# Adaptive-norm transformer block with mLSTM, two attention types and gated feed-forward

A Trainium2 kernel in Tile, and a series of changes to it. Each change is traced through the code, then its result is given.

The kernel runs one hybrid block over 512 rows of width 1024: an adaptive norm, projections, two mLSTM pairs, six softmax-attention pairs, an output projection and a gated feed-forward. In the projections and the feed-forward each fp32 operand is split into an F32R high part and a remainder, and three matmuls into one PSUM bank form a product. The projection groups are unrolled into `steps`; a step prefetches weights `PRE` steps ahead, runs the attention work that `at` holds for slot `j - FIRST`, and issues its matmuls in two halves. Tiles share slots by tag: 26 for `act`, and 4 `g`, 2 `s` and 2 `t` banks in PSUM. The scheduler derives the waits for data from the reads and writes in code order, so the order of the Python calls decides which write a read sees.

## The inputs

The reference program's inputs, by name, type and shape:

~~~text
x: float32 [1, 512, 1024]
c: float32 [1, 1024]
w_ada: float32 [1, 1024, 6144]
b_ada: float32 [1, 6144]
norm1_g: float32 [1, 1024]
norm2_g: float32 [1, 1024]
w_in: float32 [1, 1024, 3342]
fox_f_bias: float32 [1, 6]
fox_q_g: float32 [1, 64]
fox_k_g: float32 [1, 64]
ml_conv_w: float32 [1, 4, 512]
ml_conv_b: float32 [1, 512]
ml_i_bias: float32 [1, 4]
ml_f_bias: float32 [1, 4]
ml_h_g: float32 [1, 256]
moba_q_g: float32 [1, 64]
moba_k_g: float32 [1, 64]
w_out: float32 [1, 1024, 1024]
w_gate_up: float32 [1, 1024, 5632]
w_down: float32 [1, 2816, 1024]
~~~

## The kernel

This version passes the check below.

~~~python
from contextlib import ExitStack
import concourse.bass as bass
import concourse.tile as tile
from concourse import mybir
from concourse.masks import make_identity
from concourse._compat import with_exitstack
F32 = mybir.dt.float32
F32R = mybir.dt.float32r
I32 = mybir.dt.int32
AF = mybir.ActivationFunctionType
ALU = mybir.AluOpType
AX = mybir.AxisListType
PSUM = bass.MemoryType.PSUM
P = 128
SEQ = 512
NT = SEQ // P
D = 1024
NK = D // P
DFF = 2816
NJ = DFF // P
EPS = 1e-6
NPRM = 88
NS = 4
WB = 6
WS = 4
SHK = 6
PRE = 4
FIRST = 13
LAG = 2
ADA0 = 6
OKT = (0, 1, 2, 3, 4, 5)
PTB = 2
SB = 4
BIG = 1e30
FQ, FK, FV, FF = 0, 384, 768, 1152
MQK, MV, MO = 1158, 1670, 1934
BQ, BK, BV = 2190, 2574, 2958
@with_exitstack
def hybrid_block_kernel(
    ctx: ExitStack,
    tc: tile.TileContext,
    x, c, w_ada, b_ada, w_in, ml_h_g, w_out, w_gate_up, w_down, prm, gate_b, alibi, out,
    dbg=None,
):
    nc = tc.nc
    V, S, G, TE, SY = nc.vector, nc.scalar, nc.gpsimd, nc.tensor, nc.sync
    dbg = dbg or {}
    def dump(key, src):
        if key in dbg:
            SY.dma_start(dbg[key], src)
    cp = ctx.enter_context(tc.tile_pool(name="cp", bufs=1))
    ps = ctx.enter_context(tc.tile_pool(name="ps", bufs=1, space=PSUM))
    PSB = {"g": 4, "s": 2, "t": 2}
    def bank(tag, name):
        return ps.tile([P, 512], F32, tag=tag, name=name, bufs=PSB[tag])
    def f32(ap):
        return ap.bitcast(F32)
    ident = cp.tile([P, P], F32, name="ident")
    make_identity(nc, ident)
    ones = cp.tile([P, P], F32, name="ones")
    G.memset(ones, 1.0)
    tri = cp.tile([P, P], F32, name="tri")
    G.memset(tri, 1.0)
    G.affine_select(out=tri, in_=tri, pattern=[[1, P]], compare_op=ALU.is_ge,
                    fill=0.0, base=0, channel_multiplier=-1)
    mask = cp.tile([P, 512], F32, name="mask")
    G.memset(mask, 0.0)
    G.affine_select(out=mask[:, 384:512], in_=mask[:, 384:512], pattern=[[-1, P]],
                    compare_op=ALU.is_ge, fill=BIG, base=0, channel_multiplier=1)
    maskT = cp.tile([P, P], F32, name="maskT")
    G.memset(maskT, 0.0)
    G.affine_select(out=maskT, in_=maskT, pattern=[[1, P]], compare_op=ALU.is_ge,
                    fill=BIG, base=0, channel_multiplier=-1)
    cT = cp.tile([P, 8], F32, name="cT")
    SY.dma_start(cT, c[0].rearrange("(p k) -> p k", k=8))
    prmT = cp.tile([P, NPRM], F32, name="prmT")
    SY.dma_start(prmT, prm)
    gbias = cp.tile([P, 14], F32, name="gbias")
    SY.dma_start(gbias, gate_b.partition_broadcast(P))
    cs = cp.tile([P, 8], F32, name="cs")
    S.activation(cs, cT, AF.Silu)
    b1sc = cp.tile([P, 2, 8], F32, name="b1sc")
    V.tensor_scalar(b1sc[:, 0, :], prmT[:, 8:16], 1.0, None, op0=ALU.add)
    V.tensor_scalar(b1sc[:, 1, :], prmT[:, 32:40], 1.0, None, op0=ALU.add)
    gq8 = cp.tile([P, 2], F32, name="gq8")
    V.tensor_scalar(gq8[:, 0:1], prmT[:, 84:85], -0.125, None, op0=ALU.mult)
    V.tensor_scalar(gq8[:, 1:2], prmT[:, 86:87], -0.125, None, op0=ALU.mult)
    w_ada_v = w_ada[0].rearrange("(p k) n -> p k n", k=8)
    tiny = ctx.enter_context(tc.tile_pool(name="tiny", bufs=2))
    def rsqrt_(y, v, tag):
        shp = list(v.shape)
        sh = tiny.tile(shp, I32, tag=tag + "s", name=tag + "s")
        a = tiny.tile(shp, F32, tag=tag + "a", name=tag + "a")
        b = tiny.tile(shp, F32, tag=tag + "b", name=tag + "b")
        V.tensor_scalar(sh, v.bitcast(I32), 1, None, op0=ALU.logical_shift_right)
        V.tensor_scalar(y.bitcast(I32), sh, -1.0, float(0x5F3759DF), op0=ALU.mult, op1=ALU.add)
        for _ in range(3):
            V.scalar_tensor_tensor(a, y, -0.5, v, op0=ALU.mult, op1=ALU.mult)
            V.tensor_tensor(b, a, y, op=ALU.mult)
            V.scalar_tensor_tensor(y, b, 1.5, y, op0=ALU.add, op1=ALU.mult)
    def mm3(o, ah, al, wh, wl, start, stop):
        TE.matmul(o, ah, wh, start=start, stop=False)
        TE.matmul(o, ah, wl, start=False, stop=False)
        TE.matmul(o, al, wh, start=False, stop=stop)
    g1b = cp.tile([P, D], F32, name="g1b")
    mod2 = cp.tile([P, 2, 8], F32, name="mod2")
    actp = ctx.enter_context(tc.tile_pool(name="actp", bufs=1))
    st = ExitStack()
    def act_tile(name, dt=F32R):
        return actp.tile([P, 512], dt, tag="act", name=name, bufs=26)
    def act_pair(name):
        return act_tile(name + "h"), act_tile(name + "l")
    hnT = [act_pair(f"hn{k}") for k in range(NK)]
    yT = [None] * NK
    qkz = [act_tile(f"qkz{m}", F32) for m in range(4)]
    adp = ctx.enter_context(tc.tile_pool(name="adp", bufs=2))
    wp = ctx.enter_context(tc.tile_pool(name="wp", bufs=WB))
    def wload(src, n, name, lo=None):
        s_ = wp.tile([P, 512], F32, tag="ws", name=name + "s", bufs=WS)
        for a, o in (src if isinstance(src, list) else [(src, 0)]):
            if len(a.shape) == 3:
                w_ = a.shape[1] * a.shape[2]
                SY.dma_start(s_[:, o:o + w_].rearrange("p (a b) -> p a b", a=a.shape[1]), a)
            else:
                SY.dma_start(s_[:, o:o + a.shape[-1]], a)
        h_ = wp.tile([P, 512], F32R, tag="wh", name=name + "h")
        S.activation(h_[:, :n], s_[:, :n], AF.Copy)
        l_ = wp.tile([P, 512], F32R, tag="wl", name=name + "l")
        (lo or V).tensor_tensor(l_[:, :n], s_[:, :n], f32(h_[:, :n]), op=ALU.subtract)
        return h_, l_
    with ExitStack() as s0:
        xp = s0.enter_context(tc.tile_pool(name="xp", bufs=1))
        ap_ = s0.enter_context(tc.tile_pool(name="ap", bufs=2))
        xt = []
        ss = cp.tile([P, NT], F32, name="ss")
        v1 = cp.tile([P, NT], F32, name="v1")
        rs = cp.tile([P, NT], F32, name="rs")
        for t in range(NT):
            xx = xp.tile([P, D], F32, name=f"x{t}")
            SY.dma_start(xx, x[0, t * P:(t + 1) * P, :])
            xt.append(xx)
        for th in (slice(0, 2), slice(2, 4)):
            for t in (th.start, th.start + 1):
                sq = ap_.tile([P, D], F32, tag="sq", name=f"sq{t}")
                S.activation(sq, xt[t], AF.Square, accum_out=ss[:, t:t + 1])
            V.tensor_scalar(v1[:, th], ss[:, th], 1.0 / D, EPS, op0=ALU.mult, op1=ALU.add)
            rsqrt_(rs[:, th], v1[:, th], "n4")
            V.tensor_scalar(xt[th.start], xt[th.start], rs[:, th.start:th.start + 1], None, op0=ALU.mult)
            S.activation(xt[th.start + 1], xt[th.start + 1], AF.Copy, scale=rs[:, th.start + 1:th.start + 2])
        gT = [bank("g", f"gT{m}") for m in range(4)]
        for kc in range(NK):
            asc = ap_.tile([P, 8, P], F32, tag="asc", name=f"asc{kc}", bufs=3)
            SY.dma_start(asc, w_ada_v[:, :, D + kc * P:D + kc * P + P])
            ash = ap_.tile([P, 8, P], F32, tag="ash", name=f"ash{kc}", bufs=3)
            SY.dma_start(ash, w_ada_v[:, :, kc * P:kc * P + P])
            wh, wl = wload(w_in[0, kc * P:(kc + 1) * P, MQK:MQK + 512], 512, f"w0{kc}")
            a1 = ap_.tile([P, P], F32, tag="a1", name=f"a1{kc}")
            a2 = ap_.tile([P, P], F32, tag="a2", name=f"a2{kc}")
            V.tensor_scalar(a1, asc[:, 0, :], cs[:, 0:1], None, op0=ALU.mult)
            for k in range(1, 8):
                V.scalar_tensor_tensor(a1, asc[:, k, :], cs[:, k:k + 1], a1, op0=ALU.mult, op1=ALU.add)
            S.activation(a2, ash[:, 0, :], AF.Copy, scale=cs[:, 0:1])
            for k in range(1, SHK):
                S.activation(ash[:, k, :], ash[:, k, :], AF.Copy, scale=cs[:, k:k + 1])
                G.tensor_tensor(a2, a2, ash[:, k, :], op=ALU.add)
            pc = bank("t", f"pc{kc}")
            TE.matmul(pc[:, 0:1], a1, ones[:, 0:1], start=True, stop=True)
            for k in range(SHK, 8):
                TE.matmul(pc[:, 1:2], ash[:, k, :], cs[:, k:k + 1], start=k == SHK, stop=False)
            TE.matmul(pc[:, 1:2], a2, ones[:, 0:1], start=SHK == 8, stop=True)
            m1 = ap_.tile([P, 2], F32, tag="m1", name=f"m1{kc}")
            V.scalar_tensor_tensor(m1[:, 0:1], pc[:, 0:1], b1sc[:, 0, kc:kc + 1],
                                   prmT[:, 48 + kc:49 + kc], op0=ALU.add, op1=ALU.mult)
            V.tensor_tensor(m1[:, 1:2], pc[:, 1:2], prmT[:, kc:kc + 1], op=ALU.add)
            px = bank("s", f"px{kc}")
            for t in range(NT):
                TE.transpose(px[:, t * P:(t + 1) * P], xt[t][:, kc * P:(kc + 1) * P], ident)
            hf = ap_.tile([P, 512], F32, tag="hf", name=f"hf{kc}")
            S.activation(hf, px, AF.Identity, scale=m1[:, 0:1], bias=m1[:, 1:2])
            hh, hl = hnT[kc]
            S.activation(hh, hf, AF.Copy)
            V.tensor_tensor(hl, hf, f32(hh), op=ALU.subtract)
            for m in range(4):
                ms = slice(m * P, (m + 1) * P)
                TE.matmul(gT[m], wh[:, ms], hh, start=kc == 0, stop=False)
                TE.matmul(gT[m], wh[:, ms], hl, start=False, stop=False)
                TE.matmul(gT[m], wl[:, ms], hh, start=False, stop=kc == NK - 1)
        for m in range(4):
            w3 = prmT[:, 76 + m:77 + m]
            cb = prmT[:, 80 + m:81 + m]
            cy = ap_.tile([P, 512], F32, tag="cy", name=f"cy{m}")
            S.activation(cy, gT[m], AF.Identity, scale=w3, bias=cb)
            for d in (1, 2, 3):
                wt = prmT[:, 64 + 4 * (3 - d) + m:65 + 4 * (3 - d) + m]
                V.scalar_tensor_tensor(cy[:, d:512], gT[m][:, 0:512 - d], wt, cy[:, d:512],
                                       op0=ALU.mult, op1=ALU.add)
            S.activation(qkz[m], cy, AF.Silu)
    for m in range(4):
        dump(f"qkz{m}", qkz[m])
    hp = st.enter_context(tc.tile_pool(name="hp", bufs=1, reuse_waits="tile"))
    steps = []
    def add_group(name, kts, srcf, n, lhs, after):
        box = {}
        def load(kt):
            box["w", kt] = wload(srcf(kt), n, f"{name}w{kt}", G if kt % 2 else V)
        def half(kt, hb):
            if kt == kts[0]:
                for t in (2 * hb, 2 * hb + 1):
                    box[t] = bank("g", f"{name}{t}")
            wh, wl = box["w", kt]
            ah, al = lhs(kt)
            for t in (2 * hb, 2 * hb + 1):
                tsl = slice(t * P, (t + 1) * P)
                mm3(box[t][:, :n], ah[:, tsl], al[:, tsl], wh[:, :n], wl[:, :n],
                    kt == kts[0], kt == kts[-1])
            if kt == kts[-1] and hb == 1:
                after([box[t] for t in range(NT)])
        for kt in kts:
            steps.append((lambda kt=kt: load(kt), lambda hb, kt=kt: half(kt, hb)))
    KTS = list(range(NK))
    def hn(kt):
        return hnT[kt]
    Vm = [hp.tile([P, NT, 2, 130], F32R, tag="V", name=f"Vm{i}", bufs=4) for i in range(2)]
    for i in range(2):
        G.memset(f32(Vm[i][:, :, :, 128:130]), 1.0)
    gt = hp.tile([P, NT, 14], F32, name="gt")
    ng = [P, NT, 10]
    Fc = hp.tile(ng, F32, name="Fc")
    ar = hp.tile(ng, F32, name="ar")
    em = hp.tile([P, NT, 4], F32, name="em")
    RW = hp.tile([P, 512], F32R, name="RW")
    G.memset(f32(RW[0:64, :]), 0.0)
    sel = hp.tile([64, 4, P], F32R, name="sel")
    AL = hp.tile([64, 512], F32R, name="AL")
    def row_constants():
        self_ = hp.tile([P, 512], F32, tag="P1", name="self_", bufs=SB)[0:64, :]
        sv = self_.rearrange("p (h e) -> p h e", h=4)
        G.memset(self_, 1.0)
        for r0 in (0, 32):
            for sg_ in (1, -1):
                G.affine_select(out=sv[r0:r0 + 32], in_=sv[r0:r0 + 32], pattern=[[sg_, 4], [0, P]],
                                compare_op=ALU.is_ge, fill=0.0, base=0, channel_multiplier=-sg_)
        V.tensor_copy(sel, sv)
        al = hp.tile([P, 512], F32, tag="P1", name="al", bufs=SB)
        SY.dma_start(al[0:6, :], alibi)
        S.activation(AL[0:6, :], al[0:6, :], AF.Copy)
        V.tensor_tensor(AL[32:38, :], al[0:6, :], f32(AL[0:6, :]), op=ALU.subtract)
    def after_a(pA):
        for t in range(NT):
            V.tensor_tensor(gt[:, t, :], pA[t][:, 256:270], gbias, op=ALU.add)
        for t in range(NT):
            for i in range(2):
                src = pA[t][:, i * P:(i + 1) * P].rearrange("p (h e) -> p h e", h=2)
                S.activation(Vm[i][:, t, :, 0:64], src, AF.Copy)
                V.tensor_tensor(Vm[i][:, t, :, 64:128], src, f32(Vm[i][:, t, :, 0:64]), op=ALU.subtract)
    def gates_1():
        fx = gt[:, :, 4:14]
        lf, u_, z_, z2, pl = (hp.tile(ng, F32, name=n) for n in ("lf", "u_", "z_", "z2", "pl"))
        V.scalar_tensor_tensor(u_, fx, -1.0, fx, op0=ALU.mult, op1=ALU.max)
        S.activation(u_, u_, AF.Exp, scale=-1.0)
        V.tensor_scalar(z_, u_, 2.0, None, op0=ALU.add)
        V.reciprocal(z_, z_)
        V.tensor_tensor(z_, z_, u_, op=ALU.mult)
        V.tensor_tensor(z2, z_, z_, op=ALU.mult)
        V.tensor_scalar(pl, z2, 1.0 / 17.0, None, op0=ALU.mult)
        for kk in range(7, 0, -1):
            V.scalar_tensor_tensor(pl, pl, 1.0 / (2 * kk + 1), z2, op0=ALU.add, op1=ALU.mult)
        V.scalar_tensor_tensor(pl, pl, 1.0, z_, op0=ALU.add, op1=ALU.mult)
        V.tensor_scalar(lf, fx, 0.0, None, op0=ALU.min)
        V.scalar_tensor_tensor(lf, pl, -2.0, lf, op0=ALU.mult, op1=ALU.add)
        pre = hp.tile([P, 2, 10], F32, name="pre")
        V.tensor_tensor(pre[:, 0, :], lf[:, 0, :], lf[:, 1, :], op=ALU.add)
        V.tensor_tensor(pre[:, 1, :], pre[:, 0, :], lf[:, 2, :], op=ALU.add)
        return lf, pre
    def gates_2(lf, pre):
        pF = bank("t", "pF")
        for t in range(NT):
            o = pF[:, t * 10:(t + 1) * 10]
            TE.matmul(o, tri, lf[:, t, :], start=True, stop=t == 0)
            if t:
                TE.matmul(o, ones, lf[:, 0, :] if t == 1 else pre[:, t - 2, :], start=False, stop=True)
        V.tensor_copy(Fc, pF[:, 0:40].rearrange("p (t g) -> p t g", t=NT))
        V.tensor_tensor(ar[:, :, 0:4], gt[:, :, 0:4], Fc[:, :, 0:4], op=ALU.subtract)
        V.tensor_copy(ar[:, :, 4:10], Fc[:, :, 4:10])
    def gates_3():
        pR = bank("t", "pR")
        for t in range(NT):
            TE.transpose(pR[0:10, t * P:(t + 1) * P], ar[:, t, :], ident)
        rr = hp.tile([P, 512], F32, tag="P1", name="rr", bufs=SB)
        V.tensor_copy(rr[0:10, :], pR[0:10, :])
        Mr = hp.tile([P, 512], F32, tag="P1", name="Mr", bufs=SB)[0:4, :]
        V.tensor_tensor_scan(Mr, rr[0:4, :], rr[0:4, :], 0.0, op0=ALU.max, op1=ALU.max)
        S.activation(RW[0:4, :], Mr, AF.Copy)
        V.tensor_tensor(RW[32:36, :], Mr, f32(RW[0:4, :]), op=ALU.subtract)
        S.activation(RW[64:74, :], rr[0:10, :], AF.Copy)
        rh = hp.tile([P, 512], F32, tag="P1", name="rh", bufs=SB)
        V.tensor_copy(rh[0:10, :], f32(RW[64:74, :]))
        V.tensor_tensor(RW[96:106, :], rr[0:10, :], rh[0:10, :], op=ALU.subtract)
        return Mr
    def gates_4(Mr):
        pM = bank("t", "pM")
        for t in range(NT):
            TE.transpose(pM[:, t * 4:(t + 1) * 4], Mr[:, t * P:(t + 1) * P], ident[0:4, 0:4])
        V.tensor_tensor(em, Fc[:, :, 0:4], pM[:, 0:16].rearrange("p (t g) -> p t g", t=NT), op=ALU.add)
        S.activation(em, em, AF.Exp, scale=-1.0)
    def ada_half(c0, name, bias):
        acc = adp.tile([P, 512], F32, tag="aacc", name=name, bufs=1)
        for k in range(8):
            s_ = adp.tile([P, 512], F32, tag="ast", name=f"{name}s{k}", bufs=2)
            SY.dma_start(s_, w_ada_v[:, k, c0:c0 + 512])
            if k == 0:
                V.tensor_scalar(acc, s_, cs[:, 0:1], None, op0=ALU.mult)
            else:
                V.scalar_tensor_tensor(acc, s_, cs[:, k:k + 1], acc, op0=ALU.mult, op1=ALU.add)
            yield
        if bias:
            s_ = adp.tile([P, 512], F32, tag="ast", name=f"{name}b", bufs=2)
            SY.dma_start(s_[0:1, :], b_ada[:, c0:c0 + 512])
            V.tensor_tensor(acc[0:1, :], acc[0:1, :], s_[0:1, :], op=ALU.add)
        yield
        return acc
    def ada_row(c0, dst, name):
        for hf_ in range(2):
            acc = yield from ada_half(c0 + 512 * hf_, f"{name}{hf_}", True)
            pb = bank("t", f"{name}p{hf_}")
            TE.matmul(pb, ones, acc, start=True, stop=True)
            S.activation(dst[:, 512 * hf_:512 * hf_ + 512], pb, AF.Copy)
    def ada_col(c0, name, idx):
        m = mod2[:, idx, :]
        for hf_ in range(2):
            acc = yield from ada_half(c0 + 512 * hf_, f"{name}{hf_}", False)
            pb = bank("t", f"{name}p{hf_}")
            for k in range(4):
                TE.matmul(pb[:, k:k + 1], acc[:, k * P:(k + 1) * P], ones[:, 0:1], start=True, stop=True)
            h4 = slice(4 * hf_, 4 * hf_ + 4)
            b_ = b1sc[:, 1, h4] if idx == 0 else prmT[:, 24 + 4 * hf_:28 + 4 * hf_]
            V.tensor_tensor(m[:, h4], pb[:, 0:4], b_, op=ALU.add)
        if idx == 0:
            V.tensor_tensor(m, m, prmT[:, 56:64], op=ALU.mult)
    def ada_all():
        yield from ada_row(2 * D, g1b, "g1")
        yield from ada_col(4 * D, "sc2", 0)
        yield from ada_col(3 * D, "sh2", 1)
    ada = ada_all()
    MIX = [hp.tile([P, 512], F32R, name=f"MIX{i}") for i in range(NS)]
    K1 = [hp.tile([P, 512], F32R, name=f"K1{i}") for i in range(NS)]
    Q2 = [hp.tile([P, 512], F32R, name=f"Q2{i}") for i in range(NS)]
    K2 = [hp.tile([P, 512], F32R, name=f"K2{i}") for i in range(NS)]
    for i in range(NS):
        G.memset(f32(Q2[i][64:66, :]), 1.0)
    slot_no = [0]
    def pairt(name):
        return hp.tile([P, 512], F32R, tag="pair", name=name, bufs=4)
    def cpd(dst, src):
        SY.dma_start(f32(dst), f32(src))
    def stack(qh, ql, kh, kl, bias=None):
        ops = []
        for j in range(2):
            js = slice(64 * j, 64 * j + 64)
            i_ = slot_no[0] = (slot_no[0] + 1) % NS
            mix, k1, q2, k2 = MIX[i_], K1[i_], Q2[i_], K2[i_]
            cpd(mix[0:64, :], qh[js, :])
            cpd(mix[64:128, :], ql[js, :])
            cpd(k1[0:64, :], kh[js, :])
            cpd(k1[64:128, :], kh[js, :])
            cpd(q2[0:64, :], qh[js, :])
            cpd(k2[0:64, :], kl[js, :])
            if bias is not None:
                bt, b0 = bias(j)
                cpd(k2[64:65, :], bt[b0:b0 + 1, :])
                cpd(k2[65:66, :], bt[b0 + 32:b0 + 33, :])
            ops.append((mix, k1, q2, k2))
        return ops
    def split_chunk(ci, src, eng):
        yT[ci] = act_pair(f"y{ci}")
        yh, yl = yT[ci]
        S.activation(yh, src, AF.Copy)
        eng.tensor_tensor(yl, src, f32(yh), op=ALU.subtract)
    gmo = hp.tile([P, NT, 256], F32, name="gmo")
    def after_e(pE):
        hgb = hp.tile([P, 256], F32, tag="rsq", name="hgb", bufs=2)
        SY.dma_start(hgb, ml_h_g.partition_broadcast(P))
        for t in range(NT):
            S.activation(gmo[:, t, :], pE[t][:, 0:256], AF.Tanh, scale=0.5)
            G.tensor_scalar(gmo[:, t, :], gmo[:, t, :], 0.5, 0.5, op0=ALU.mult, op1=ALU.add)
            G.tensor_tensor(gmo[:, t, :], gmo[:, t, :], hgb, op=ALU.mult)
    NSLOT = 80
    at = {i: [] for i in range(-10, NSLOT)}
    def plan_mlstm(pr, s0):
        b = {}
        def prep():
            zq, zk = qkz[pr], qkz[2 + pr]
            qh, ql, kh, kl = (pairt(f"m{n}{pr}") for n in ("qh", "ql", "kh", "kl"))
            S.activation(qh, zq, AF.Copy)
            G.tensor_tensor(ql, zq, f32(qh), op=ALU.subtract)
            S.activation(kh, zk, AF.Copy, scale=0.125)
            V.scalar_tensor_tensor(kl, zk, 0.125, f32(kh), op0=ALU.mult, op1=ALU.subtract)
            b["ops"] = stack(qh, ql, kh, kl)
            b["num"] = hp.tile([P, NT, 2, 64], F32, tag="num", name=f"num{pr}", bufs=2)
            b["den"] = tiny.tile([P, NT, 2], F32, tag="den", name=f"den{pr}", bufs=2)
        def front(j, kt):
            h = 2 * pr + j
            mix, k1, q2, k2 = b["ops"][j]
            if kt == 0:
                b["mb"] = mb = bank("t", f"mb{h}")
                TE.matmul(mb, sel[:, h, :], RW[0:64, :], start=True, stop=True)
                b["smh", j] = hp.tile([P, 1664], F32R, tag="PTh", name=f"smh{h}", bufs=PTB)
                b["sml", j] = hp.tile([P, 1664], F32R, tag="PTl", name=f"sml{h}", bufs=PTB)
            mb, smh, sml = b["mb"], b["smh", j], b["sml", j]
            n = 512 - P * kt
            q0 = kt * P
            sb = bank("s", f"ms{h}{kt}")
            TE.matmul(sb[:, :n], k1[:, q0:q0 + P], mix[:, q0:], start=True, stop=False)
            TE.matmul(sb[:, :n], k2[0:64, q0:q0 + P], q2[0:64, q0:], start=False, stop=True)
            ac = ar[:, kt, h:h + 1]
            E = hp.tile([P, 512], F32, tag="P1", name=f"E{h}{kt}", bufs=SB)
            V.scalar_tensor_tensor(E[:, 0:P], mb[:, q0:q0 + P], ac, maskT,
                                   op0=ALU.subtract, op1=ALU.max)
            S.activation(E[:, 0:P], E[:, 0:P], AF.Exp, scale=-1.0)
            if n > P:
                S.activation(E[:, P:n], mb[:, q0 + P:], AF.Exp, scale=-1.0, bias=ac)
            sm = hp.tile([P, 512], F32, tag="P1", name=f"sm{h}{kt}", bufs=SB)
            V.tensor_tensor(sm[:, :n], sb[:, :n], E[:, :n], op=ALU.mult)
            dst = slice(512 * kt, 512 * kt + n)
            S.activation(smh[:, dst], sm[:, :n], AF.Copy)
            G.tensor_tensor(sml[:, dst], sm[:, :n], f32(smh[:, dst]), op=ALU.subtract)
        def pv(j, q2_):
            h = 2 * pr + j
            smh, sml, num, den = b["smh", j], b["sml", j], b["num"], b["den"]
            ob = bank("t", f"mo{h}{q2_}")
            for qq in range(2):
                qt = 2 * q2_ + qq
                oo = ob[:, 130 * qq:130 * qq + 130]
                for part in (smh, sml):
                    for kt in range(qt + 1):
                        blk = slice(384 * kt + P * qt, 384 * kt + P * qt + P)
                        TE.matmul(oo, part[:, blk], Vm[pr][:, kt, j, :],
                                  start=kt == 0 and part is smh, stop=kt == qt and part is sml)
            ov = ob[:, 0:260].rearrange("p (a e) -> p a e", a=2)
            ts_ = slice(2 * q2_, 2 * q2_ + 2)
            nl = hp.tile([P, 2, 64], F32, tag="nl", name=f"nl{h}{q2_}", bufs=2)
            S.activation(nl, ov[:, :, 64:128], AF.Copy)
            V.tensor_tensor(num[:, ts_, j, :], ov[:, :, 0:64], nl, op=ALU.add)
            V.tensor_copy(den[:, ts_, j], ov[:, :, 128])
        def post_1():
            num, den = b["num"], b["den"]
            bc = [P, NT, 2, 64]
            ab = tiny.tile([P, NT, 2], F32, tag="ab", name=f"ab{pr}")
            V.scalar_tensor_tensor(ab, den, -1.0, den, op0=ALU.mult, op1=ALU.max)
            V.tensor_tensor(ab, ab, em[:, :, 2 * pr:2 * pr + 2], op=ALU.max)
            V.reciprocal(ab, ab)
            V.tensor_tensor(num, num, ab.unsqueeze(3).to_broadcast(bc), op=ALU.mult)
            hsq = hp.tile(bc, F32, tag="yp", name=f"hsq{pr}", bufs=2)
            S.activation(hsq, num, AF.Square)
            hv = tiny.tile([P, NT, 2], F32, tag="hv", name=f"hv{pr}")
            hr = tiny.tile([P, NT, 2], F32, tag="hr", name=f"hr{pr}")
            V.tensor_reduce(hv, hsq, axis=AX.X, op=ALU.add)
            V.tensor_scalar(hv, hv, 1.0 / 64, EPS, op0=ALU.mult, op1=ALU.add)
            rsqrt_(hr, hv, "n8")
            V.tensor_tensor(num, num, hr.unsqueeze(3).to_broadcast(bc), op=ALU.mult)
            ym = num.rearrange("p t h e -> p t (h e)")
            V.tensor_tensor(ym, ym, gmo[:, :, pr * P:(pr + 1) * P], op=ALU.mult)
            b["ym"] = ym
        def post_2():
            pt = bank("t", f"myt{pr}")
            for t in range(NT):
                TE.transpose(pt[:, t * P:(t + 1) * P], b["ym"][:, t, :], ident)
            split_chunk(3 + pr, pt, V)
        at[s0 - 3].append(prep)
        for j in range(2):
            for kt in range(NT):
                at[s0 + 4 * j + kt].append(lambda j=j, kt=kt: front(j, kt))
            at[s0 + 4 * j + 3].append(lambda j=j: pv(j, 0))
            at[s0 + 4 * j + 5].append(lambda j=j: pv(j, 1))
        at[s0 + 10].append(post_1)
        at[s0 + 13].append(post_2)
    proj = {}
    def add_qkv(nm, c0, pr):
        def after(gg):
            raw = hp.tile([P, NT, 4, 64], F32, tag="raw", name=f"{nm}raw{pr}", bufs=2)
            vt = hp.tile([P, NT * 256], F32R, tag="V", name=f"{nm}v{pr}", bufs=4,
                         padded_shape=[P, NT * 260]).rearrange("p (t b e) -> p t b e", t=NT, b=4)
            ssq = tiny.tile([P, NT, 4], F32, tag="ssq", name=f"{nm}ssq{pr}")
            rst = tiny.tile([P, NT, 4], F32, tag="rst", name=f"{nm}rst{pr}")
            for t in range(NT):
                src = gg[t][:, 0:256].rearrange("p (h e) -> p h e", h=4)
                S.activation(raw[:, t], src, AF.Copy)
                vs = gg[t][:, 256:384].rearrange("p (b e) -> p b e", b=2)
                S.activation(vt[:, t, 0:4:3, :], vs, AF.Copy)
                V.tensor_tensor(vt[:, t, 1:3, :], vs, f32(vt[:, t, 0:4:3, :]), op=ALU.subtract)
                sq = hp.tile([P, 4, 64], F32, tag="rsq", name=f"{nm}sq{pr}{t}", bufs=2)
                S.activation(sq, raw[:, t], AF.Square)
                V.tensor_reduce(ssq[:, t, :], sq, axis=AX.X, op=ALU.add)
            V.tensor_scalar(ssq, ssq, 1.0 / 64, EPS, op0=ALU.mult, op1=ALU.add)
            rsqrt_(rst, ssq, "n16")
            G.tensor_tensor(raw, raw, rst.unsqueeze(3).to_broadcast([P, NT, 4, 64]), op=ALU.mult)
            proj[nm, pr] = raw, vt
        add_group(f"{nm}{pr}", KTS, lambda kt: w_in[0, kt * P:(kt + 1) * P, c0:c0 + 1152].rearrange(
            "p (s n) -> p s n", s=3)[:, :, pr * P:(pr + 1) * P], 384, hn, after)
    def blkview(tl, qt):
        full = tl[:, P * qt:P * qt + 1]
        ap = [list(full.ap[0]), [384, qt + 1], [1, P]]
        return bass.AP(tensor=full.tensor, offset=full.offset, ap=ap)
    def plan_softmax(nm, pr, s0, gq, gk, brow, ci):
        b = {}
        def prep(i):
            raw, vt = proj[nm, pr]
            gcol, lab = ((gq, "q"), (gk, "k"))[i]
            pt = bank("t", f"{nm}{lab}t{pr}")
            for t in range(NT):
                TE.transpose(pt[:, t * P:(t + 1) * P],
                             raw[:, t, 2 * i:2 * i + 2, :].rearrange("p a e -> p (a e)"), ident)
            hi, lo = pairt(f"{nm}{lab}h{pr}"), pairt(f"{nm}{lab}l{pr}")
            S.activation(hi, pt, AF.Copy, scale=gcol)
            V.scalar_tensor_tensor(lo, pt, gcol, f32(hi), op0=ALU.mult, op1=ALU.subtract)
            b[lab] = hi, lo
            if i == 1:
                b["ops"] = stack(*b["q"], *b["k"], bias=lambda j: brow(2 * pr + j))
                b["yp"] = hp.tile([P, 512], F32, tag="yp", name=f"{nm}yp{pr}", bufs=2)
        def front(j, qt):
            h = 2 * pr + j
            mix, k1, q2, k2 = b["ops"][j]
            n = (qt + 1) * P
            qs = slice(qt * P, (qt + 1) * P)
            sb = bank("s", f"{nm}s{h}{qt}")
            TE.matmul(sb[:, :n], mix[:, qs], k1[:, :n], start=True, stop=False)
            TE.matmul(sb[:, :n], q2[0:66, qs], k2[0:66, :n], start=False, stop=True)
            mn = tiny.tile([P, 1], F32, tag="mn", name=f"{nm}mn{h}{qt}", bufs=4)
            V.tensor_tensor_reduce(out=sb[:, :n], in0=sb[:, :n], in1=mask[:, 512 - n:512],
                                   op0=ALU.add, op1=ALU.min, scale=1.0, scalar=3e38, accum_out=mn)
            p1 = hp.tile([P, 512], F32, tag="P1", name=f"{nm}p1{h}{qt}", bufs=SB)
            ls = tiny.tile([P, 1], F32, tag="ls", name=f"{nm}ls{h}{qt}", bufs=4)
            S.activation(p1[:, :n], sb[:, :n], AF.Exp, scale=-1.0, bias=mn, accum_out=ls)
            V.reciprocal(ls, ls)
            G.tensor_scalar(p1[:, :n], p1[:, :n], ls, 1.0, op0=ALU.mult, op1=ALU.mult)
            b["p", j, qt] = p1
        def back(j, qt):
            h = 2 * pr + j
            if qt == 0:
                b["pth", j] = hp.tile([P, 1664], F32R, tag="PTh", name=f"{nm}pth{h}", bufs=PTB)
                b["ptl", j] = hp.tile([P, 1664], F32R, tag="PTl", name=f"{nm}ptl{h}", bufs=PTB)
            p1 = b["p", j, qt]
            pt = bank("t", f"{nm}pt{h}{qt}")
            for kt in range(qt + 1):
                TE.transpose(pt[:, kt * P:(kt + 1) * P], p1[:, kt * P:(kt + 1) * P], ident)
            src = pt[:, :(qt + 1) * P].rearrange("p (k e) -> p k e", e=P)
            dh, dl = blkview(b["pth", j], qt), blkview(b["ptl", j], qt)
            S.activation(dh, src, AF.Copy)
            V.tensor_tensor(dl, src, f32(dh), op=ALU.subtract)
        def pv(j):
            h = 2 * pr + j
            js = slice(64 * j, 64 * j + 64)
            yp, vt = b["yp"], proj[nm, pr][1]
            pth, ptl = b["pth", j], b["ptl", j]
            ob = bank("t", f"{nm}o{h}")
            for part in (pth, ptl):
                for kt in range(NT):
                    lv = vt[:, kt, 2 * j:2 * j + 2, :].rearrange("p a e -> p (a e)")
                    TE.matmul(ob[:, kt * P:], lv, part[:, 512 * kt:384 * kt + 512],
                              start=kt == 0 and part is pth, stop=kt == NT - 1 and part is ptl)
            os_ = slice(64 - 64 * j, 128 - 64 * j)
            S.activation(yp[js, :], ob[os_, :], AF.Copy)
            V.tensor_tensor(yp[js, :], ob[js, :], yp[js, :], op=ALU.add)
            if j == 1:
                dump(f"y{ci}", yp)
                split_chunk(ci, yp, G if ci < 7 else V)
        at[s0 - 4].append(lambda: prep(0))
        at[s0 - 3].append(lambda: prep(1))
        for j in range(2):
            for qt in range(NT):
                at[s0 + 4 * j + qt].append(lambda j=j, qt=qt: front(j, qt))
                at[s0 + 4 * j + qt + LAG].append(lambda j=j, qt=qt: back(j, qt))
            at[s0 + 4 * j + 3 + LAG + 1].append(lambda j=j: pv(j))
    x1 = []
    def add_x1(t, hf_, pb, eng):
        hs = slice(512 * hf_, 512 * hf_ + 512)
        tm = hp.tile([P, 512], F32, tag="P1", name=f"ot{t}{hf_}", bufs=SB)
        V.tensor_tensor(tm, pb, g1b[:, hs], op=ALU.mult)
        eng.tensor_tensor(x1[t][hf_], x1[t][hf_], tm, op=ALU.add)
    def wo(kc, hf_):
        return w_out[0, kc * P:(kc + 1) * P, 512 * hf_:512 * hf_ + 512]
    def load_x1():
        x1.extend([[act_tile(f"x1{t}{b}", F32) for b in range(2)] for t in range(NT)])
        for b in range(2):
            for t in range(NT):
                SY.dma_start(x1[t][b], x[0, t * P:(t + 1) * P, 512 * b:512 * b + 512])
    def after_o(hf_):
        def f(gg):
            for t in range(NT):
                add_x1(t, hf_, gg[t], G)
        return f
    add_group("A", KTS, lambda kt: [(w_in[0, kt * P:(kt + 1) * P, MV:MV + 264], 0),
                                    (w_in[0, kt * P:(kt + 1) * P, FF:FF + 6], 264)], 270, hn, after_a)
    add_group("E", KTS, lambda kt: w_in[0, kt * P:(kt + 1) * P, MO:MO + 256], 256, hn, after_e)
    add_qkv("F", FQ, 0)
    add_qkv("F", FQ, 1)
    add_qkv("F", FQ, 2)
    for pr in range(3):
        add_qkv("B", BQ, pr)
    for hf_ in range(2):
        add_group(f"o{hf_}", OKT, lambda kt, hf_=hf_: wo(kt, hf_), 512, lambda kt: yT[kt], after_o(hf_))
    gs = {}
    row_constants()
    def g12():
        gs["lf"] = gates_1()
    def g3():
        gates_2(*gs["lf"])
    def g4():
        gs["M"] = gates_3()
    plan_mlstm(0, 0)
    plan_mlstm(1, 8)
    for i in range(3):
        plan_softmax("F", i, 16 + 8 * i, gq8[:, 0:1], prmT[:, 85:86], lambda h: (RW, 68 + h), i)
    for i in range(3):
        plan_softmax("B", i, 40 + 8 * i, gq8[:, 1:2], prmT[:, 87:88], lambda h: (AL, h), 5 + i)
    last = max(i for i in at if at[i])
    extra = {8: [g12], 9: [g3], 10: [g4], 11: [lambda: gates_4(gs["M"])], len(steps) - 2 * len(OKT) + 2: [load_x1]}
    for j in range(PRE):
        steps[j][0]()
    for j, (load, half) in enumerate(steps):
        if j + PRE < len(steps):
            steps[j + PRE][0]()
        todo = list(at.get(j - FIRST, []))
        n1 = (len(todo) + 1) // 2
        for f in todo[:n1]:
            f()
        half(0)
        for f in todo[n1:] + extra.get(j, []):
            f()
        half(1)
        if j >= ADA0:
            next(ada, None)
    for _ in ada:
        pass
    late = {}
    for kc in range(OKT[-1] + 1, NK):
        for hf_ in range(2):
            late[kc, hf_] = wload(wo(kc, hf_), 512, f"ol{kc}{hf_}", G if hf_ else V)
    lk = sorted({kc for kc, _ in late})
    for s in range(len(steps) - FIRST, last + 1):
        for f in at[s]:
            f()
    for t in range(NT):
        tsl = slice(t * P, (t + 1) * P)
        pbs = [bank("g", f"ol{t}{hf_}") for hf_ in range(2)]
        for kc in lk:
            for hf_ in range(2):
                wh, wl = late[kc, hf_]
                yh, yl = yT[kc]
                mm3(pbs[hf_], yh[:, tsl], yl[:, tsl], wh, wl, kc == lk[0], kc == lk[-1])
        for hf_ in range(2):
            add_x1(t, hf_, pbs[hf_], V)
    for t in range(NT):
        for b in range(2):
            dump(f"x1{t}{b}", x1[t][b])
    st.close()
    fp = ctx.enter_context(tc.tile_pool(name="fp", bufs=1, reuse_waits="tile"))
    ss2 = fp.tile([P, NT, 2], F32, name="ss2")
    v2 = fp.tile([P, NT], F32, name="v2")
    r2 = fp.tile([P, NT], F32, name="r2")
    g2b = fp.tile([P, D], F32, name="g2b")
    h2 = [act_pair(f"h2{k}") for k in range(NK)]
    for hb in range(2):
        tt = (2 * hb, 2 * hb + 1)
        th = slice(2 * hb, 2 * hb + 2)
        xn = [fp.tile([P, D], F32, tag=f"xn{i}", name=f"xn{t}") for i, t in enumerate(tt)]
        for i, t in enumerate(tt):
            for b in range(2):
                S.activation(xn[i][:, 512 * b:512 * b + 512], x1[t][b], AF.Square,
                             accum_out=ss2[:, t, b:b + 1])
        V.tensor_tensor(v2[:, th], ss2[:, th, 0], ss2[:, th, 1], op=ALU.add)
        V.tensor_scalar(v2[:, th], v2[:, th], 1.0 / D, EPS, op0=ALU.mult, op1=ALU.add)
        rsqrt_(r2[:, th], v2[:, th], "n2")
        for i, t in enumerate(tt):
            for b in range(2):
                V.tensor_scalar(xn[i][:, 512 * b:512 * b + 512], x1[t][b], r2[:, t:t + 1], None,
                                op0=ALU.mult)
        tsl = slice(256 * hb, 256 * hb + 256)
        for kp in range(NK // 2):
            px = bank("s", f"p2{hb}{kp}")
            hf = fp.tile([P, 512], F32, tag="hf2", name=f"hf2{hb}{kp}", bufs=2)
            for kk in range(2):
                kc = 2 * kp + kk
                for i in range(2):
                    TE.transpose(px[:, (2 * kk + i) * P:(2 * kk + i + 1) * P],
                                 xn[i][:, kc * P:(kc + 1) * P], ident)
                o = slice(256 * kk, 256 * kk + 256)
                sc_, sh_ = mod2[:, 0, kc:kc + 1], mod2[:, 1, kc:kc + 1]
                if kk:
                    V.tensor_scalar(hf[:, o], px[:, o], sc_, sh_, op0=ALU.mult, op1=ALU.add)
                else:
                    S.activation(hf[:, o], px[:, o], AF.Identity, scale=sc_, bias=sh_)
                S.activation(h2[kc][0][:, tsl], hf[:, o], AF.Copy)
                V.tensor_tensor(h2[kc][1][:, tsl], hf[:, o], f32(h2[kc][0][:, tsl]), op=ALU.subtract)
    gu_v = w_gate_up[0].rearrange("p (b n) -> p b n", b=2)
    aT = [(fp.tile([P, 512], F32R, name=f"ah{j}"), fp.tile([P, 512], F32R, name=f"al{j}"))
          for j in range(NJ)]
    ada2 = ada_row(5 * D, g2b, "g2")
    def glu(j, gate, up):
        sg = fp.tile([P, 512], F32, tag="sg", name=f"sg{j}", bufs=2)
        if isinstance(gate, tuple):
            for g_, u_, o in zip(gate, up, (slice(0, 256), slice(256, 512))):
                S.activation(sg[:, o], g_[:, 0:256], AF.Silu)
                V.tensor_tensor(sg[:, o], u_[:, 0:256], sg[:, o], op=ALU.mult)
        else:
            S.activation(sg, gate, AF.Silu)
            V.tensor_tensor(sg, up, sg, op=ALU.mult)
        S.activation(aT[j][0], sg, AF.Copy)
        G.tensor_tensor(aT[j][1], sg, f32(aT[j][0]), op=ALU.subtract)
    def wgu(kc, j0, n):
        return gu_v[kc * P:(kc + 1) * P, :, j0 * P:j0 * P + n]
    for j, tags in ((0, "gggg"), (1, "sstt")):
        ws = [wload([(wgu(2 * k, j, P), 0), (wgu(2 * k + 1, j, P), 256)], 512, f"fw{j}{k}")
              for k in range(NK // 2)]
        bb = [bank(tg, f"f{j}{i}") for i, tg in enumerate(tags)]
        for hb in range(2):
            hs = slice(256 * hb, 256 * hb + 256)
            for kc in range(NK):
                wh, wl = ws[kc // 2]
                hh, hl = h2[kc]
                for i in range(2):
                    o = bb[2 * hb + i][:, 0:256]
                    cs_ = slice(256 * (kc % 2) + i * P, 256 * (kc % 2) + (i + 1) * P)
                    TE.matmul(o, wh[:, cs_], hh[:, hs], start=kc == 0, stop=False)
                    TE.matmul(o, wh[:, cs_], hl[:, hs], start=False, stop=False)
                    TE.matmul(o, wl[:, cs_], hh[:, hs], start=False, stop=kc == NK - 1)
        glu(j, (bb[0], bb[2]), (bb[1], bb[3]))
    for jp in range(1, NJ // 2):
        tags = ("s", "s", "t", "t") if jp % 2 == 0 else ("g", "g", "g", "g")
        bb = [bank(tg, f"f{jp}{i}") for i, tg in enumerate(tags)]
        for kc in range(NK):
            wh, wl = wload(wgu(kc, 2 * jp, 256), 512, f"fw{jp}{kc}")
            hh, hl = h2[kc]
            for i in range(4):
                cs_ = slice(i * P, (i + 1) * P)
                TE.matmul(bb[i], wh[:, cs_], hh, start=kc == 0, stop=False)
                TE.matmul(bb[i], wh[:, cs_], hl, start=False, stop=False)
                TE.matmul(bb[i], wl[:, cs_], hh, start=False, stop=kc == NK - 1)
        for i in range(2):
            glu(2 * jp + i, bb[i], bb[2 + i])
        for _ in range(3):
            next(ada2, None)
    for hf_ in range(2):
        hs = slice(512 * hf_, 512 * hf_ + 512)
        tags = ("s", "s", "t", "t") if hf_ == 1 else ("g", "g", "g", "g")
        gg = [bank(tg, f"d{hf_}{t}") for t, tg in enumerate(tags)]
        for j in range(NJ):
            wh, wl = wload(w_down[0, j * P:(j + 1) * P, hs], 512, f"dw{hf_}{j}")
            for t in range(NT):
                tsl = slice(t * P, (t + 1) * P)
                mm3(gg[t], aT[j][0][:, tsl], aT[j][1][:, tsl], wh, wl, j == 0, j == NJ - 1)
        for t in range(NT):
            ot = fp.tile([P, 512], F32, tag="sg", name=f"fo{hf_}{t}", bufs=2)
            V.tensor_tensor(ot, gg[t], g2b[:, hs], op=ALU.mult)
            V.tensor_tensor(ot, ot, x1[t][hf_], op=ALU.add)
            SY.dma_start(out[0, t * P:(t + 1) * P, hs], ot)
_SMALL = ["norm1_g", "norm2_g", "ml_conv_w", "ml_conv_b"]
def _layout(inputs):
    import numpy as np
    got = {n: np.ascontiguousarray(inputs[n]) for n in
           ("x", "c", "w_ada", "b_ada", "w_in", "ml_h_g", "w_out", "w_gate_up", "w_down")}
    rows = [inputs["b_ada"]] + [inputs[n] for n in _SMALL]
    for n in ("fox_q_g", "fox_k_g", "moba_q_g", "moba_k_g"):
        rows += [inputs[n], inputs[n]]
    flat = np.concatenate([np.asarray(r).reshape(-1) for r in rows])
    got["prm"] = np.ascontiguousarray(flat.reshape(NPRM, P).T)
    got["gate_b"] = np.concatenate([np.asarray(inputs[n]).reshape(1, -1)
                                    for n in ("ml_i_bias", "ml_f_bias", "fox_f_bias")], axis=1)
    slopes = np.exp2(-8.0 * np.arange(1, 7, dtype=np.float32) / 6).astype(np.float32)
    got["alibi"] = np.ascontiguousarray(-slopes[:, None] * np.arange(SEQ, dtype=np.float32)[None, :])
    return got
def kernel(**inputs):
    import concourse.bacc as _bacc
    import concourse.tile as _tile
    from concourse import mybir as _mybir
    from concourse.bass_utils import run_bass_kernel_spmd as _run
    nc = _bacc.Bacc("TRN2", target_bir_lowering=False, num_devices=1,
                    dynamic_dma_scratch_size=1024)
    arrays, args = {}, []
    for name, a in _layout(inputs).items():
        arrays[f"in_{name}_dram"] = a
        args.append(nc.dram_tensor(f"in_{name}_dram", a.shape, _mybir.dt.from_np(a.dtype), kind="ExternalInput").ap())
    args.append(nc.dram_tensor("out_0_dram", (1, SEQ, D), _mybir.dt.float32, kind="ExternalOutput").ap())
    with _tile.TileContext(nc) as tc:
        hybrid_block_kernel(tc, *args)
    r = _run(nc, [arrays], core_ids=[0])
    return r.results[0]["out_0_dram"]
~~~

## The check

Each version is built for the chip and then run in the instruction-level simulator with its race detector on. The run must end, and the outputs must be finite and agree with the reference within bounds. A version can fail by a data race (a PSUM bank conflict among them), a semaphore race, a deadlock, NaN or inf, wrong values, a read of memory that it has not written, or a refusal by the build. The simulator fills memory that was never written with NaN and refuses most reads of bytes that still belong to an earlier tile. Tile gives a tile its slot at its first write; tiles of one tag take their slots in the order in which the code first writes them, while other ready work may be reordered; a deadlock over slots is found when the kernel is built.

## Change 1, to the kernel above

~~~diff
--- before.py
+++ after.py
@@ -25,10 +25,13 @@
 WS = 4
 SHK = 6
 PRE = 4
-FIRST = 13
+FIRST = 12.5
+RATE = 1.1
+POST = 58
+PREP = 4
 LAG = 2
 ADA0 = 6
-OKT = (0, 1, 2, 3, 4, 5)
+OKT = (0, 1, 2, 5, 3, 4)
 PTB = 2
 SB = 4
 BIG = 1e30
@@ -168,6 +171,7 @@
             for k in range(SHK, 8):
                 TE.matmul(pc[:, 1:2], ash[:, k, :], cs[:, k:k + 1], start=k == SHK, stop=False)
             TE.matmul(pc[:, 1:2], a2, ones[:, 0:1], start=SHK == 8, stop=True)
+            TE.matmul(pc[:, 0:1], a1, ones[:, 0:1], start=True, stop=True)
             m1 = ap_.tile([P, 2], F32, tag="m1", name=f"m1{kc}")
             V.scalar_tensor_tensor(m1[:, 0:1], pc[:, 0:1], b1sc[:, 0, kc:kc + 1],
                                    prmT[:, 48 + kc:49 + kc], op0=ALU.add, op1=ALU.mult)
@@ -472,8 +476,8 @@
                 at[s0 + 4 * j + kt].append(lambda j=j, kt=kt: front(j, kt))
             at[s0 + 4 * j + 3].append(lambda j=j: pv(j, 0))
             at[s0 + 4 * j + 5].append(lambda j=j: pv(j, 1))
-        at[s0 + 10].append(post_1)
-        at[s0 + 13].append(post_2)
+        at[POST + pr].append(post_1)
+        at[POST + pr + 3].append(post_2)
     proj = {}
     def add_qkv(nm, c0, pr):
         def after(gg):
@@ -564,8 +568,8 @@
             if j == 1:
                 dump(f"y{ci}", yp)
                 split_chunk(ci, yp, G if ci < 7 else V)
-        at[s0 - 4].append(lambda: prep(0))
-        at[s0 - 3].append(lambda: prep(1))
+        at[s0 - PREP].append(lambda: prep(0))
+        at[s0 - PREP + 1].append(lambda: prep(1))
         for j in range(2):
             for qt in range(NT):
                 at[s0 + 4 * j + qt].append(lambda j=j, qt=qt: front(j, qt))
@@ -591,12 +595,12 @@
         return f
     add_group("A", KTS, lambda kt: [(w_in[0, kt * P:(kt + 1) * P, MV:MV + 264], 0),
                                     (w_in[0, kt * P:(kt + 1) * P, FF:FF + 6], 264)], 270, hn, after_a)
-    add_group("E", KTS, lambda kt: w_in[0, kt * P:(kt + 1) * P, MO:MO + 256], 256, hn, after_e)
     add_qkv("F", FQ, 0)
     add_qkv("F", FQ, 1)
     add_qkv("F", FQ, 2)
     for pr in range(3):
         add_qkv("B", BQ, pr)
+    add_group("E", KTS, lambda kt: w_in[0, kt * P:(kt + 1) * P, MO:MO + 256], 256, hn, after_e)
     for hf_ in range(2):
         add_group(f"o{hf_}", OKT, lambda kt, hf_=hf_: wo(kt, hf_), 512, lambda kt: yT[kt], after_o(hf_))
     gs = {}
@@ -613,19 +617,23 @@
         plan_softmax("F", i, 16 + 8 * i, gq8[:, 0:1], prmT[:, 85:86], lambda h: (RW, 68 + h), i)
     for i in range(3):
         plan_softmax("B", i, 40 + 8 * i, gq8[:, 1:2], prmT[:, 87:88], lambda h: (AL, h), 5 + i)
-    last = max(i for i in at if at[i])
-    extra = {8: [g12], 9: [g3], 10: [g4], 11: [lambda: gates_4(gs["M"])], len(steps) - 2 * len(OKT) + 2: [load_x1]}
+    queue = []
+    for i in sorted(at):
+        queue += [(i + k / len(at[i]), f) for k, f in enumerate(at[i])]
+    extra = {8: [g12], 9: [g3], 10: [g4], 11: [lambda: gates_4(gs["M"])],
+             len(steps) - 2 * len(OKT) + 2: [load_x1]}
+    def attend(now):
+        while queue and (now is None or queue[0][0] <= (now - FIRST) * RATE):
+            queue.pop(0)[1]()
     for j in range(PRE):
         steps[j][0]()
     for j, (load, half) in enumerate(steps):
         if j + PRE < len(steps):
             steps[j + PRE][0]()
-        todo = list(at.get(j - FIRST, []))
-        n1 = (len(todo) + 1) // 2
-        for f in todo[:n1]:
-            f()
+        attend(j)
         half(0)
-        for f in todo[n1:] + extra.get(j, []):
+        attend(j + 0.5)
+        for f in extra.get(j, []):
             f()
         half(1)
         if j >= ADA0:
@@ -633,13 +641,11 @@
     for _ in ada:
         pass
     late = {}
-    for kc in range(OKT[-1] + 1, NK):
+    for kc in (6, 7):
         for hf_ in range(2):
             late[kc, hf_] = wload(wo(kc, hf_), 512, f"ol{kc}{hf_}", G if hf_ else V)
     lk = sorted({kc for kc, _ in late})
-    for s in range(len(steps) - FIRST, last + 1):
-        for f in at[s]:
-            f()
+    attend(None)
     for t in range(NT):
         tsl = slice(t * P, (t + 1) * P)
         pbs = [bank("g", f"ol{t}{hf_}") for hf_ in range(2)]
~~~

The change replaces the per-step slot lookup with a fractional-time queue drained by attend, moves group E behind the B groups, delays post_1 and post_2, reorders OKT, and repeats the a1 matmul into pc. Two things are to be checked: whether gmo and each yT chunk are written in code order before post_1 and the o groups read them, and whether act slots free in time with hnT held through E.

Group E now fills steps 56 to 63, so `after_e` writes `gmo` in `half(1)` of step 63. `post_1` has keys 58 and 59; `(now - FIRST) * RATE` reaches 58.3 at 65.5 and 59.4 at 66.5. Group o0 reads chunks 0, 1, 2, 5, 3, 4 at steps 64 to 69. Chunks 0 to 2 have keys below 43 and chunk 5 one below 51, drained by steps 52 and 59. `post_2`, keys 61 and 62, runs in `attend(j)` of steps 68 (61.05) and 69 (62.15), ahead of `half(0)`. Chunks 6 and 7 are read after `attend(None)`. Every read follows its write.

`act` has 26 slots: 16 for `hnT`, 4 for `qkz`, 6 for chunks 0 to 2. The mLSTM `prep` calls, keys -3 and 5, read `qkz` last, which leaves 4 slots for chunks 5 and 6. E's last matmuls free 16 more; `load_x1` at step 66 takes 8, chunks 3, 4 and 7 take 6.

The repeated `a1` matmul rewrites column 0 with the same sum. By the Trainium skill's PSUM page a start clears bits, not data, so column 1 stays.

Verdict: it passes the check.

Result: the version passed the check.

## Change 2, on top of change 1

~~~diff
--- before.py
+++ after.py
@@ -171,7 +171,6 @@
             for k in range(SHK, 8):
                 TE.matmul(pc[:, 1:2], ash[:, k, :], cs[:, k:k + 1], start=k == SHK, stop=False)
             TE.matmul(pc[:, 1:2], a2, ones[:, 0:1], start=SHK == 8, stop=True)
-            TE.matmul(pc[:, 0:1], a1, ones[:, 0:1], start=True, stop=True)
             m1 = ap_.tile([P, 2], F32, tag="m1", name=f"m1{kc}")
             V.scalar_tensor_tensor(m1[:, 0:1], pc[:, 0:1], b1sc[:, 0, kc:kc + 1],
                                    prmT[:, 48 + kc:49 + kc], op0=ALU.add, op1=ALU.mult)
@@ -192,11 +191,16 @@
         for m in range(4):
             w3 = prmT[:, 76 + m:77 + m]
             cb = prmT[:, 80 + m:81 + m]
-            cy = ap_.tile([P, 512], F32, tag="cy", name=f"cy{m}")
-            S.activation(cy, gT[m], AF.Identity, scale=w3, bias=cb)
+            gs_ = ap_.tile([P, 512], F32, tag="gs", name=f"gs{m}", bufs=4)
+            if m % 2:
+                V.tensor_copy(gs_, gT[m])
+            else:
+                S.activation(gs_, gT[m], AF.Copy)
+            cy = ap_.tile([P, 512], F32, tag="cy", name=f"cy{m}", bufs=4)
+            S.activation(cy, gs_, AF.Identity, scale=w3, bias=cb)
             for d in (1, 2, 3):
                 wt = prmT[:, 64 + 4 * (3 - d) + m:65 + 4 * (3 - d) + m]
-                V.scalar_tensor_tensor(cy[:, d:512], gT[m][:, 0:512 - d], wt, cy[:, d:512],
+                V.scalar_tensor_tensor(cy[:, d:512], gs_[:, 0:512 - d], wt, cy[:, d:512],
                                        op0=ALU.mult, op1=ALU.add)
             S.activation(qkz[m], cy, AF.Silu)
     for m in range(4):
~~~

The change drops the second a1 matmul into pc, copies each gT bank to an SBUF tile gs_ that the convolution then reads, and gives gs_ and cy four buffers each. Two things are to be checked: whether column 0 of pc still holds its sum after the start=True matmul on column 1, and whether each gs_ is fully written before its shifted reads, with the larger ap_ pool fitting in SBUF.

The `a1` matmul with `start=True, stop=True` leaves a finished sum in column 0 of `pc`. The matmul for k = 6 then starts column 1 through `start=k == SHK`; k = 7 and `a2` follow without a start. The Trainium skill's PSUM page says that a starting matmul clears the written bits of its whole bank, on the 32-partition quadrants that it writes, and leaves the data. The next access to column 0 is the read in `V.scalar_tensor_tensor(m1[:, 0:1], pc[:, 0:1], ...`, so it gets the sum. Column 1's bit is set by k = 6, so the other two add.

One instruction writes all 512 columns of each `gs_`: `V.tensor_copy` for m = 1 and 3, `S.activation` for 0 and 2. The `cy` activation and the three reads of `gs_[:, 0:512 - d]` come later in code on the same tile and wait for it. Four buffers serve four values of m.

`ap_` now takes about 54 KiB per partition, `xp` 16, `actp` 52, `wp` 32, `adp` 6, `cp` and `tiny` about 11: roughly 171 KiB, inside the 208 KiB that the skill's SBUF page gives.

Verdict: it passes the check.

Result: the version passed the check.

## Change 3, to the kernel above

~~~diff
--- before.py
+++ after.py
@@ -396,7 +396,7 @@
             S.activation(kh, zk, AF.Copy, scale=0.125)
             V.scalar_tensor_tensor(kl, zk, 0.125, f32(kh), op0=ALU.mult, op1=ALU.subtract)
             b["ops"] = stack(qh, ql, kh, kl)
-            b["num"] = hp.tile([P, NT, 2, 64], F32, tag="num", name=f"num{pr}", bufs=2)
+            b["num"] = hp.tile([P, NT, 2, 64], F32, tag="num", name=f"num{pr}", bufs=1)
             b["den"] = tiny.tile([P, NT, 2], F32, tag="den", name=f"den{pr}", bufs=2)
         def front(j, kt):
             h = 2 * pr + j
@@ -591,8 +591,8 @@
         return f
     add_group("A", KTS, lambda kt: [(w_in[0, kt * P:(kt + 1) * P, MV:MV + 264], 0),
                                     (w_in[0, kt * P:(kt + 1) * P, FF:FF + 6], 264)], 270, hn, after_a)
+    add_qkv("F", FQ, 0)
     add_group("E", KTS, lambda kt: w_in[0, kt * P:(kt + 1) * P, MO:MO + 256], 256, hn, after_e)
-    add_qkv("F", FQ, 0)
     add_qkv("F", FQ, 1)
     add_qkv("F", FQ, 2)
     for pr in range(3):
~~~

The change gives the num tag one buffer instead of two and places projection group F0 ahead of group E. Two things are to be checked: whether the num slot of the first mLSTM pair can be released by its post_2 when pv of the second pair first writes num, and whether after_e writes gmo in code order before post_1 reads it.

`num0` is first written by `pv` at slot 3 and last read by the transposes of `post_2` at slot 13. `num1` is first written by `pv` at slot 11, so with `bufs=1` that write waits, and its source `mo20` keeps one of two `t` banks. The `t` tiles next in code order, an `ada_row` bank, `mb3` and the `prep(0)` bank of F0, pass through the other bank; `mb3` needs only the `front` calls of slots 12 to 15, which read no `num`. Then `myt0` gets that bank and `num0` is released. There is no circle.

Group A holds steps 0 to 7, F0 8 to 15, E 16 to 23, so `after_e` runs inside `half(1)` of step 23. `post_1` of the first pair is at slot 10, and 10 + `FIRST` is also step 23. `at[10]` holds `post_1` and one `front`, so `n1` is 1 and `post_1` runs before `half(0)`.

Its multiply by `gmo[:, :, pr * P:(pr + 1) * P]` thus precedes every write of `gmo`. Those bytes still belong to an earlier tile, and the simulator refuses the read, or they were never written.

Verdict: it reads memory that it has not written, or goes out of bounds.

Result: the version read memory that it had not written, or went out of bounds.

~~~text
RuntimeError: Attempt to read data for sbuf tensor gmo_733 (id: 157) accessed memory that's potentially conflicting with
  - cy2_684 (line 191, id: 130)
  - cy3_690 (line 191, id: 131)
~~~
